# A change to a kernel

A Trainium2 kernel in raw Bass. Each change is traced through the code before it is run; then its result is given, and at the end why.

## The inputs

From the reference program:

~~~python
D_MODEL = 1024
BATCH = 1
SEQ = 256
DEPTH = 1
N_HEADS = 8
HEAD_DIM = 64
ATTN_WIDTH = N_HEADS * HEAD_DIM
ROPE_THETA = 10000.0
MOBA_BLOCK = 256
MOBA_TOPK = 3
Q_CHUNK = 64
SSM_GROUP_SIZE = 16
SSM_GROUPS = 32
SSM_WIDTH = SSM_GROUPS * SSM_GROUP_SIZE
SSM_STATE = 64
DT_MIN = 0.001
DT_MAX = 0.1
IN_WIDTH = SSM_WIDTH + 3 * ATTN_WIDTH + 2 * D_MODEL
N_EXPERTS = 32
TOP_K = 4
D_FF = D_MODEL
SWIGLU_ALPHA = 1.702
SWIGLU_LIMIT = 7.0
MOE_BLOCK = 128
NORM_EPS = 1e-6
NEG_INF = -1e30
DEPTH_2 = 2
NEG_INF_2 = -1e30
TINY = 1e-30
D_FF_2 = 2816
Q_BLOCK = 128
MLA_HEADS = 8
MLA_NOPE = 64
MLA_ROPE = 32
MLA_V = 64
MLA_Q_LORA = 256
MLA_KV_LORA = 128
GLA_HEADS = 4
GLA_DK = 64
GLA_DV = 128
GLA_GATE_RANK = 16
GLA_GATE_TAU = 16.0
GLA_CHUNK = 64
NSA_HEADS = 16
NSA_KV_GROUPS = 4
NSA_HEAD_DIM = 64
NSA_CMP_LEN = 32
NSA_CMP_STRIDE = 16
NSA_CMP_HIDDEN = 128
NSA_SEL_LEN = 64
NSA_TOP_N = 16
NSA_WINDOW = 512
NSA_Q_BLOCK = 64
NSA_FORCE_SCORE = 1e4
HY_IN = sum(HY_SPLITS)
def setup_inputs(seed=0):
    out = dict(first_inputs(seed))
    for name, value in second_inputs(seed + 1).items():
        if name != "x":
            out[name + "_2"] = value
    return out
def setup_inputs(seed=0):
    import zlib
    import numpy as np
    out = dict(_drawn_inputs(seed))
    spreads = {}
    factors = {'ffn_post_g': 3.179,
     'ssm_lam_re': 200.0,
     'b_gate': 8.0,
     'b_up': 8.0,
     'b_down': 8.0,
     'ffn_norm_2': 3.745,
     'mix_norm_2': 3.271,
     'mla_q_norm_2': 8.0,
     'mla_kv_norm_2': 8.0,
     'gla_b_a_2': 3.35,
     'gla_out_norm_2': 7.688,
     'nsa_pos_k_2': 21.42,
     'final_norm_2': 22.846,
     'nsa_pos_v_2': 23.142,
     'ssm_c_re': 4.657}
    for name, (base, spread) in spreads.items():
        noise = np.random.default_rng([zlib.crc32(name.encode()), seed]).standard_normal(out[name].shape)
        drawn = base * np.exp(spread * noise) if base else spread * noise
        out[name] = jnp.asarray(drawn.astype(out[name].dtype))
    for name, factor in factors.items():
        out[name] = (out[name] * factor).astype(out[name].dtype)
    return out
~~~

## The kernel

This version passes the check below. Parts that the changes do not touch are left out, as marked.

~~~python
from contextlib import ExitStack
import numpy as np
import concourse.bass as bass
from concourse import mybir
F32 = mybir.dt.float32
F32R = mybir.dt.float32r
BF16 = mybir.dt.bfloat16
I32 = mybir.dt.int32
ALU = mybir.AluOpType
ACT = mybir.ActivationFunctionType
AX_X = mybir.AxisListType.X
P = 128
S = 256
TT = S // P
D = 1024
KT = D // P
# ... lines 17 to 19 left out
E = 32
# ... lines 21 to 28 left out
MOE_STEPS = 2
MOE_COLS = 512
MOE_PIECE = 4096
# ... lines 32 to 46 left out
SSM_Q = 4
# ... lines 48 to 57 left out
SLOT = STEP_WIDTH
# ... lines 59 to 76 left out
def offsets(table):
    at, out = 0, {}
    for name, width in table:
        out[name] = (at, at + width)
        at += width
    return out, at
PARAM_AT, PARAM_W = offsets(PARAMS)
CONST_AT, CONST_W = offsets(CONSTS)
ANGLE_AT, ANGLE_W = offsets([(n, w) for n, _, _, w in ANGLES])
ADA_GROUP = 2048
ADA_PARTS = ((0, 1, 2), (3, 4, 5), (6, 7))
# ... lines 88 to 96 stand in the diff
 mix_square post_square post_mean post_root
 router_pe router_dve router_exp y_init y_kept tie_loaded bias_loaded
# ... lines 99 to 107 stand in the diff
class Steps:
    def __init__(self, engine, sem):
        self.engine, self.sem, self.n = engine, sem, 0
    def mark(self, instruction):
        instruction.then_inc(self.sem, 1)
        self.n += 1
        return instruction
    def wait(self):
        self.engine.wait_ge(self.sem, self.n)
NSA_ORDER = (2, 0, 1, 3, 4)
# ... lines 118 to 123 stand in the diff
        self.n = self.pair = self.first_n = self.first_pair = None
def plan_ring(sig):
    freed = [None] * 3
    landed = [0] * 3
    plan, order = {}, []
    turn = 0
    def item(name, src, width, done, slot=None):
        nonlocal turn
        if slot is None:
            slot = turn % 3
            turn += 1
        landed[slot] += 16
        plan[name] = Item(src, width, slot, freed[slot], landed[slot])
        order.append(plan[name])
        freed[slot] = done
    def ada(j, slot):
        done = (sig["ada_rows"], j // 3 + 1) if j % 3 == 2 else (sig["ada_ready"], j + 1)
        item(f"ada{j}", ("ada", j), ADA_TAIL if j % 3 == 2 else SLOT, done, slot=slot)
    for j in range(3):
# ... lines 143 to 157 stand in the diff
        item(f"merge{j}", ("merge", j), SLOT, (sig["merge_ready"], 2 * j + 2))
    for j in range(2):
        item(f"w_out{j}", ("w_out", j), 4096, (sig["out_ready"], 2 * j + 2))
    before = list(order)
    freed = [(sig["moe_gu"], len(MOE_PLAN[0].events))] * 3
    order.clear()
# ... lines 164 to 177 left out
    for at, j in enumerate(NSA_ORDER):
# ... lines 179 to 185 left out
def par(k, name, a=None, b=None):
    lo, hi = PARAM_AT[name]
    return k["params"][:, lo + (a or 0):(lo + b if b is not None else hi)]
def con(k, name, a=None, b=None):
    lo, hi = CONST_AT[name]
# ... lines 191 to 202 left out
def cond_vector(k, dve):
# ... lines 204 to 206 left out
    k["vs"].mark(dve.tensor_tensor(k["cond"][:, KT:2 * KT], k["cond"][:, 0:KT], k["cond"][:, 2 * KT:3 * KT], ALU.mult))
# ... lines 208 to 210 left out
    dve.drain().then_inc(s["cond_ready"], 1)
    for name, ahead in (("gu_drained", 2), ("act_ready", 1)):
        dve.drain().then_inc(s[name], ahead)
def ada_tensor(k, pe, j):
    s = k["sig"]
    g, part = divmod(j, 3)
    it = k["plan"][f"ada{j}"]
    bank = k["ps"][(4, 0, 1)[g]]
    pe.wait_ge(k["landed"][it.slot], it.landed)
    for kk, kt in enumerate(ADA_PARTS[part]):
        for c in range(4):
# ... lines 222 to 233 stand in the diff
    if plus:
        lo, hi = plus
        vs.mark(dve.scalar_tensor_tensor(out=r[lo:hi, :], in0=r[lo:hi, :], scalar=1.0, in1=gain[lo:hi, :], op0=ALU.add, op1=ALU.mult))
    if times:
        lo, hi = times
        vs.mark(dve.tensor_tensor(r[lo:hi, :], r[lo:hi, :], gain[lo:hi, :], ALU.mult))
    vs.wait()
    dve.drain().then_inc(s["ada_rows"], 1)
def ada_columns_tensor(k, pe):
    s = k["sig"]
    pe.wait_ge(s["ada_rows"], 1)
    for c in range(4):
        mm = pe.matmul(k["ps"][6][:, 4 * c:4 * c + 4], k["ada_r"][:, 0, c * P:(c + 1) * P], con(k, "ident")[:, 0:P:32], start=True, stop=True)
    mm.then_inc(s["gcol_ready"], 1)
# ... lines 248 to 252 left out
    at = 4 * (kt % 4) + kt // 4
    return k["gcol"][:, at + 2:at + 3], k["gcol"][:, at:at + 1]
def ada_wide_tensor(k, pe, i):
    s = k["sig"]
    g, c = divmod(i, 4)
    bank = 0 if g == 0 else c % 2
    pe.wait_ge(s["ada_rows"], g + 2)
    if i >= 1:
        pe.wait_ge(s["wide_read"], i if g == 0 or c == 0 else i - 1)
    sel = con(k, "ident")[:, 32 * c:32 * c + 1].to_broadcast([P, P])
    pe.matmul(k["ps"][bank][:, :], sel, k["ada_r"][:, g + 1, :], start=True, stop=True).then_inc(s["wide_ready"], 1)
def ada_wide_scalar(k, act, i):
    s = k["sig"]
    g, c = divmod(i, 4)
    bank = 0 if g == 0 else c % 2
    at = (2 + 2 * g) * D + c * 512
    act.wait_ge(s["wide_ready"], i + 1)
    act.activation(k["rows"][:, at:at + 512], k["ps"][bank][:, :], ACT.Copy).then_inc(s["wide_read"], 1)
def angles_vector(k, dve):
    s = k["sig"]
    vs = k["vs"]
# ... lines 274 to 276 left out
    for name, col, freq, w in ANGLES:
        lo, hi = ANGLE_AT[name]
# ... lines 279 to 288 left out
    for part in (PI_HI, PI_MID, PI_LO):
        vs.mark(dve.scalar_tensor_tensor(out=ang, in0=turns, scalar=-part, in1=ang, op0=ALU.mult, op1=ALU.add))
# ... lines 291 to 322 left out
    s, vs = k["sig"], k["vs"]
# ... lines 324 to 359 left out
            ins = dve.tensor_scalar(k["hT"][:, kt, :], k["ps"][b][:, kk * S:(kk + 1) * S], gain, shift, ALU.mult, ALU.add)
# ... lines 361 to 384 left out
    vs = k["vs"]
# ... lines 386 to 398 left out
            ins = dve.tensor_scalar(k["hT"][:, kt, :], turn_bank(k, b)[:, kk * S:(kk + 1) * S], gain[:, kt:kt + 1], None, ALU.mult)
# ... lines 400 to 419 left out
def project_tensor(k, pe, names, base, ncols, src, kts, start, part=None, banks=(0, 1, 2, 3), norm=None):
    s = k["sig"]
    steps = list(part or range(2 * kts * len(names)))
    if norm is not None:
        steps[:2 * KT] = [t * KT + kt for half in range(2) for t in range(TT) for kt in range(half * KT // 2, (half + 1) * KT // 2)]
    for at, m in enumerate(steps):
        (j, t), kt = divmod(m // kts, 2), m % kts
        it = k["plan"][names[j]]
        n = ncols[j]
        u = base + 2 * j + t
        if kt == 0:
            pe.wait_ge(k["landed"][it.slot], it.landed)
            if u - len(banks) >= start:
                pe.wait_ge(s["proj_act"] if t == 0 else s["proj_dve"], (u - len(banks)) // 2 + 1)
        if norm is not None and at == 0:
            pe.wait_ge(s["hT_act"], 2 * norm + 2)
        if norm is not None and at == 2:
            stream_turn_tensor(k, pe, norm, 1)
        if norm is not None and at == KT:
            pe.wait_ge(s["hT_dve"], 2 * norm + 2)
        mm = pe.matmul(k["ps"][banks[u % len(banks)]][:, 0:n], src[:, kt, t * P:(t + 1) * P], k["ring"][it.slot][:, kt * n:(kt + 1) * n], start=kt == 0, stop=kt == kts - 1)
        if kt == kts - 1:
            mm.then_inc(s["proj_ready"], 1)
def project_read(k, eng, t, base, dsts, part=None, banks=(0, 1, 2, 3), norm=None):
    s = k["sig"]
    for j in part or range(len(dsts)):
# ... lines 446 to 449 left out
        bank = k["ps"][banks[u % len(banks)]][:, 0:d.shape[1]]
# ... lines 451 to 456 left out
            eng.tensor_scalar(d, bank, scale, None, ALU.mult).then_inc(s["proj_dve"], 1)
        else:
            eng.tensor_copy(d, bank).then_inc(s["proj_dve"], 1)
def u_tensor(k, pe):
    s = k["sig"]
    it = k["plan"]["w_u"]
# ... lines 463 to 470 left out
def rope_rotate(eng, steps, dst, src, nh, half, cos, sin, tmp):
# ... lines 472 to 474 left out
    lo, hi = src[:, :, 0:half], src[:, :, half:2 * half]
# ... lines 476 to 483 left out
def angle(k, table, name, p=P):
    lo, hi = ANGLE_AT[name]
    return table[0:p, lo:hi]
def ssm_prep_vector(k, dve):
    s, vs, w = k["sig"], k["vs"], k["ssm_small"]
# ... lines 489 to 491 left out
    dt, re, theta, r, sn, cs, thi, tlo, t0, t1, t2, t3, sarg, carg, turns = (c(i) for i in range(15))
# ... lines 493 to 508 left out
def ssm_mix_vector(k, dve):
    s, vs, w = k["sig"], k["vs"], k["ssm_small"]
# ... lines 511 to 514 left out
    t0, t1, t2, t3, sarg, carg = (c(i) for i in range(8, 14))
# ... lines 516 to 553 left out
def ssm_prep_scalar(k, act, part):
    s = k["sig"]
    n = SSM_TILES
    if part == 0:
# ... lines 558 to 563 left out
def ssm_angles(k, dve, q):
# ... lines 565 to 572 stand in the diff
    for jj in range(SSM_Q):
        vs.mark(dve.tensor_scalar(b[:, jj, :], time, state(14, jj), ROUND, ALU.mult, ALU.add))
    vs.wait()
    vs.mark(dve.tensor_scalar(b, b, ROUND, None, ALU.subtract))
    vs.wait()
    for jj in range(SSM_Q):
        vs.mark(dve.scalar_tensor_tensor(out=a[:, jj, :], in0=time, scalar=state(6, jj), in1=b[:, jj, :], op0=ALU.mult, op1=ALU.subtract))
    vs.wait()
    for jj in range(SSM_Q):
        vs.mark(dve.scalar_tensor_tensor(out=a[:, jj, :], in0=time, scalar=state(7, jj), in1=a[:, jj, :], op0=ALU.mult, op1=ALU.add))
    vs.wait()
    vs.mark(dve.tensor_scalar(a, a, 0.5, -0.5, ALU.min, ALU.max))
# ... lines 585 to 591 stand in the diff
    act.wait_ge(s["trig_arg"], q + 1)
    a, b = angles_of(k, q)
    act.activation(k["table"][:, q, 1, :, :], a, ACT.Sin, scale=TURN).then_inc(s["trig_done"], 1)
    act.activation(k["table"][:, q, 0, :, :], b, ACT.Sin, scale=-TURN, bias=k["quarter"][:, 0:1]).then_inc(s["trig_done"], 1)
def ssm_rows(k, j):
    i = j % SSM_ROWS
    if i < 2:
        return k["ssm_r"][:, i, :, :, :]
    at = 4096 + 1024 * (i % 2)
    return k["ring"][i // 2][:, at:at + 1024].rearrange("p (a b c) -> p a b c", a=2, b=2)
def ssm_vector(k, dve, tiles):
    s, vs = k["sig"], k["vs"]
    n = SSM_TILES
# ... lines 605 to 612 stand in the diff
        dve.wait_ge(s["bu_ready"], j + 1)
        vs.mark(dve.tensor_tensor(A[:, :, :], bu, cosb, ALU.mult))
        dve.tensor_tensor(B[:, :, :], bu, sinb, ALU.mult).then_inc(s["bu_read"], 1)
        vs.wait()
        dve.wait_ge(s["bu_read"], j + 1)
        vs.mark(dve.tensor_tensor(A[:, 0, :], A[:, 0, :], B[:, 1, :], ALU.add))
        vs.mark(dve.tensor_tensor(A[:, 1, :], A[:, 1, :], B[:, 0, :], ALU.subtract))
        vs.wait()
        decay = k["ssm_small"][:, 3 * n + j:3 * n + j + 1].to_broadcast([P, S])
        for c in range(2):
            vs.mark(dve.tensor_tensor_scan(B[:, c, :], decay, A[:, c, :], 0.0, ALU.mult, ALU.add))
        vs.wait()
        if j >= SSM_ROWS:
            dve.wait_ge(s["ssm_y_ready"], (j - SSM_ROWS) // SSM_Q + 1)
        R = ssm_rows(k, j)
        vs.mark(dve.tensor_tensor(R[:, 0, :, :], B[:, :, :], cosb, ALU.mult))
        dve.tensor_tensor(R[:, 1, :, :], B[:, :, :], sinb, ALU.mult).then_inc(s["rotated"], 1)
        vs.wait()
        dve.wait_ge(s["rotated"], j + 1)
        if jj == SSM_Q - 1:
            dve.drain().then_inc(s["table_free"], 1)
        if jj == 1 and q >= 1:
            ssm_skip(k, dve, q - 1)
def ssm_skip(k, dve, q):
    s = k["sig"]
    dve.wait_ge(s["ssm_y_ready"], q + 1)
    lo = PARAM_AT["d_skip"][0]
    dve.scalar_tensor_tensor(out=k["ysT"][:, q, :], in0=k["uT"][:, q, :], scalar=k["params"][:, lo + q:lo + q + 1],
                             in1=k["ps"][6 + q % 2][:, 0:S], op0=ALU.mult, op1=ALU.add).then_inc(s["gelu_in"], 1)
def ssm_tensor(k, pe):
    s = k["sig"]
    it = k["plan"]["ssm_b"]
# ... lines 645 to 654 left out
    def outputs(q):
        if q >= 2:
            pe.wait_ge(s["gelu_in"], q - 1)
        if q == 0:
            pe.wait_ge(s["gcol_done"], 1)
            pe.wait_ge(s["ssm_prep_dve"], 2)
        pe.wait_ge(s["rotated"], SSM_Q * (q + 1))
        for n_, (c, trig, part) in enumerate(((0, 0, 0), (1, 1, 1), (2, 0, 1), (2, 1, 0))):
            for jj in range(SSM_Q):
# ... lines 664 to 686 stand in the diff
    it = k["plan"]["w_glu"]
    pe.wait_ge(k["landed"][it.slot], it.landed)
    pe.wait_ge(s["gelu_done"], 4)
    pe.wait_ge(s["proj_act"], 4)
    pe.wait_ge(s["proj_dve"], 4)
# ... lines 692 to 698 left out
def gelu_scalar(k, act, q):
    s = k["sig"]
    act.wait_ge(s["gelu_in"], q + 1)
    act.activation(k["ysT"][:, q, :], k["ysT"][:, q, :], ACT.Gelu_apprx_tanh).then_inc(s["gelu_done"], 1)
# ... lines 703 to 713 left out
        k["vs"].mark(dve.tensor_tensor(y, y, k["ssm_sig"][:, b, :], ALU.mult))
# ... lines 715 to 721 left out
        for src, n, col in pieces:
# ... lines 723 to 732 left out
        src = k["ps"][b % 4][0:n, 0:cols]
# ... lines 734 to 740 left out
    for src, n, col in pieces:
        p = src.shape[0]
        mm = pe.transpose(k["ps"][bank][0:n, col:col + p], src, con(k, "ident")[0:p, 0:p])
# ... lines 744 to 747 left out
    src = k["ps"][bank][0:n, 0:cols]
    eng.wait_ge(s["heads_T"], ready)
    if scalar:
        eng.activation(dst, src, ACT.Copy, scale=gain[0] if gain else 1.0).then_inc(s["heads_T_act"], 1)
# ... lines 752 to 772 left out
        for lo, keys, t in ((0, P, 0), (P, S, 1)):
# ... lines 774 to 812 left out
    s, vs = k["sig"], k["vs"]
# ... lines 814 to 891 left out
        g, at = h // (NSA_H // NSA_G), 3 * h
# ... lines 893 to 902 left out
def merge_tensor(k, pe):
    s = k["sig"]
    pe.wait_ge(s["o_copied"], 4)
    for m in range(4):
        it = k["plan"][f"merge{m}"]
# ... lines 908 to 931 left out
    s, vs = k["sig"], k["vs"]
# ... lines 933 to 935 left out
        vs.mark(dve.tensor_tensor(m, m, k["ps"][2 * (u % 2) + 1][:, :], ALU.mult))
        vs.wait()
        dve.tensor_tensor(k["catT"][:, u, :], m[:, 0:S], m[:, S:2 * S], ALU.add).then_inc(s["merged"], 1)
def out_tensor(k, pe, names, src, nxt=None):
    s = k["sig"]
    for u, (t, half) in enumerate(quarters(True)):
        if nxt is not None and u == 3:
            stream_turn_tensor(k, pe, nxt, 0)
        it = k["plan"][names[half]]
        pe.wait_ge(k["landed"][it.slot], it.landed)
        bank = k["ps"][4 + 2 * half + t]
        for kt in range(KT):
# ... lines 948 to 956 left out
        half, t = divmod(u, 2)
# ... lines 958 to 962 left out
    s, vs = k["sig"], k["vs"]
    def gained(u):
        half, t = divmod(u, 2)
# ... lines 966 to 989 left out
    s, vs = k["sig"], k["vs"]
# ... lines 991 to 999 left out
    for t, half in quarters(True):
        cols = slice(half * 512, (half + 1) * 512)
        dve.scalar_tensor_tensor(out=k["x"][:, t, cols], in0=k["xn"][:, t, cols], scalar=k["ss"][:, 4 + t:5 + t], in1=k["x"][:, t, cols], op0=ALU.mult, op1=ALU.add).then_inc(s["x_ready"], 1)
class Unit:
    def __init__(self, n, p, at, width):
        self.n, self.p, self.at, self.width, self.light = n, p, at, width, width == 32
        self.first = self.last = None
class Event:
    def __init__(self, v, unit, i):
        self.v, self.unit, self.i = v, unit, i
        self.gate_parts = ((0, 2), (1, 3)) if unit.light else ((2 * i,), (2 * i + 1,))
        self.down_parts = (4, 5) if unit.light else (4 + i,)
        self.turn_at = self.down_at = v + 1
        self.begins, self.ends = i == 0, unit.light or i == 1
class Sweep:
    def __init__(self, units, events):
        self.units, self.events = units, events
        self.slots = range(events[0].v, events[-1].v + 3)
        self.at = {e.v: e for e in events}
# ... lines 1019 to 1033 left out
    units, events, plan = [], [], []
    for a in range(MOE_SWEEPS):
        new, done = len(units), len(events)
# ... lines 1037 to 1052 left out
MOE_PLAN = moe_plan()
def moe_stream():
    out, last = [], {}
    for a, plan in enumerate(MOE_PLAN):
# ... lines 1057 to 1080 left out
    at = 16 + 4 * (kt % 4) + kt // 4
    return k["fcol"][:, at:at + 1]
def router_shift(k, kt):
    at = 2 + 4 * (kt % 4) + kt // 4
# ... lines 1085 to 1087 left out
    lo = PARAM_AT["router_w"][0]
# ... lines 1089 to 1091 left out
    for kt in range(KT):
# ... lines 1093 to 1096 left out
    lo = PARAM_AT["router_w"][0]
    for kt in range(KT):
        mm = pe.matmul(k["ps"][3][:, 0:E], router_shift(k, kt).to_broadcast([P, P]), k["params"][:, lo + kt * E:lo + (kt + 1) * E], start=kt == 0, stop=kt == KT - 1)
# ... lines 1100 to 1113 left out
    s, vs = k["sig"], k["vs"]
# ... lines 1115 to 1118 left out
        dve.tensor_copy(k["hT"][:, 0:4, t * P:(t + 1) * P], k["ps"][2 * t][:, :].rearrange("p (a b) -> p a b", a=4)).then_inc(s["hT_dve"], 1)
# ... lines 1120 to 1131 left out
    s, vs = k["sig"], k["vs"]
    xn = k["xn"][:, t, :]
    if part == 0:
        vs.mark(dve.scalar_tensor_tensor(out=xn, in0=k["x"][:, t, :], scalar=k["ss"][:, 4 + t:5 + t], in1=k["rows"][:, 4 * D:5 * D], op0=ALU.mult, op1=ALU.mult))
    else:
        vs.wait()
        dve.tensor_tensor(xn, xn, k["rows"][:, 3 * D:4 * D], ALU.add).then_inc(s["xn_ready"], 1)
# ... lines 1139 to 1153 left out
        for kt in range(KT):
# ... lines 1155 to 1159 left out
        mm = pe.matmul(k["ps"][6][:, t * E:(t + 1) * E], k["lgT"][:, t * P:(t + 1) * P], con(k, "fold"), start=True, stop=True)
    mm.then_inc(s["router_pe"], 1)
    pe.wait_ge(s["router_dve"], ROUTER_DVE["chosen"])
    bank = k["ps"][6]
# ... lines 1164 to 1169 left out
    bank = k["ps"][5]
# ... lines 1171 to 1179 left out
    for kind, rows in enumerate((k["place"], k["wtok"])):
# ... lines 1181 to 1192 left out
        for half in range(2):
# ... lines 1194 to 1196 left out
    s, vs = k["sig"], k["vs"]
# ... lines 1198 to 1202 left out
        vs.mark(dve.scalar_tensor_tensor(out=lg[:, t, :], in0=k["ps"][6][:, t * E:(t + 1) * E], scalar=k["ss"][:, 4 + t:5 + t], in1=k["router_c"][:, :], op0=ALU.mult, op1=ALU.add))
    vs.wait()
    for t in range(TT):
        vs.mark(dve.max(out=k["top8"][:, t, :], in_=lg[:, t, :]))
# ... lines 1207 to 1217 left out
    vs.mark(dve.scalar_tensor_tensor(out=k["level"][:, :, :], in0=cum, scalar=TOP_K + 0.5, in1=k["level"][:, :, :], op0=ALU.is_lt, op1=ALU.mult))
# ... lines 1219 to 1224 left out
    vs.mark(dve.scalar_tensor_tensor(out=k["keys"][0:w, :], in0=k["ps"][6][0:w, 2 * E:3 * E], scalar=float(E), in1=con(k, "tie_row")[0:w, :], op0=ALU.mult, op1=ALU.add))
    vs.mark(dve.scalar_tensor_tensor(out=k["counts"][0:w, 1:2], in0=k["ps"][7][0:w, 0:1], scalar=float(E), in1=con(k, "tie_col")[0:w, :], op0=ALU.mult, op1=ALU.add))
# ... lines 1227 to 1236 left out
        vs.mark(dve.scalar_tensor_tensor(out=k["place"][:, t, :], in0=k["ps"][5][:, t * E:(t + 1) * E], scalar=1.0, in1=k["chosen"][:, t, :], op0=ALU.add, op1=ALU.mult))
    dve.wait_ge(s["router_pe"], ROUTER_PE["order_sum"])
    dve.tensor_copy(k["order"][0:1, :], k["ps"][7][0:1, E:2 * E]).then_inc(s["router_dve"], 1)
# ... lines 1240 to 1265 left out
    s, vs = k["sig"], k["vs"]
    lo, hi = slice(E, 2 * E), slice(2 * E, 3 * E)
# ... lines 1268 to 1282 left out
    for half in range(2):
# ... lines 1284 to 1287 left out
    for half in range(2):
# ... lines 1289 to 1334 left out
    plan = MOE_PLAN[sweep]
# ... lines 1336 to 1339 left out
        for kt in range(KT):
# ... lines 1341 to 1346 left out
        bank = k["ps"][v % 2]
        at = u.n % 2 * MOE_SLOTS
# ... lines 1349 to 1383 left out
        bank = k["ps"][2 + u.n % 2]
# ... lines 1385 to 1412 left out
        for half in range(2):
# ... lines 1414 to 1455 left out
    for half in range(2):
        total = k["total"][:, t, half * 512:(half + 1) * 512]
        ins = dve.tensor_tensor(total, total, k["ps"][base + half][:, :], ALU.add)
# ... lines 1459 to 1461 left out
    plan = MOE_PLAN[sweep]
# ... lines 1463 to 1469 left out
    plan = MOE_PLAN[sweep]
# ... lines 1471 to 1489 left out
        bank = k["ps"][v % 2]
# ... lines 1491 to 1505 left out
    q0 = plan.units[0].n // 2
# ... lines 1507 to 1866 left out
def lora_tensor(k, pe, t):
    s = k["sig"]
    it = k["plan"]["lora"]
# ... lines 1870 to 1874 left out
    for i in range(4):
# ... lines 1876 to 1878 left out
        bank = lora_bank(k, u)
# ... lines 1880 to 1897 left out
def mla_rows(k, eng, steps, t, done, tmp):
    s = k["sig"]
    eng.wait_ge(s["lora_act"], 4)
    eng.wait_ge(s["lora_dve"], 4)
    cos, sin = angle(k, k["cos"], f"m{t}"), angle(k, k["sin"], f"m{t}")
    q = k["mq"][:, t, :].rearrange("p (h x) -> p h x", h=MLA_H)
    rope_rotate(eng, steps, q[:, :, MLA_NOPE:MLA_QK], q[:, :, MLA_NOPE:MLA_QK], MLA_H, MLA_ROPE // 2, cos, sin, tmp)
    kr = k["hya"][:, t, Q_LORA + KV_LORA:Q_LORA + KV_LORA + MLA_ROPE]
    kr1 = kr.unsqueeze(1)
    rope_rotate(eng, steps, kr1, kr1, 1, MLA_ROPE // 2, cos, sin, tmp)
    full = k["mk"][:, t, :].rearrange("p (h x) -> p h x", h=MLA_H)
    kv = k["mkv"][:, t, :].rearrange("p (h x) -> p h x", h=MLA_H)
    steps.mark(eng.tensor_copy(full[:, :, 0:MLA_NOPE], kv[:, :, 0:MLA_NOPE]))
    steps.mark(eng.tensor_copy(full[:, :, MLA_NOPE:MLA_QK], spread(kr, MLA_H)))
    steps.wait()
    eng.drain().then_inc(done, 1)
# ... lines 1914 to 2055 left out
def gla_silu_scalar(k, act, t):
    s = k["sig"]
    act.wait_ge(*((s["proj_act"], HY_BASE // 2 + 4) if t == 0 else (s["proj_dve"], HY_BASE // 2 + 4)))
    act.activation(k["rsig"][:, t, :], k["hyr"][:, t, :], ACT.Sigmoid).then_inc(s["gla_silu"], 1)
def gla_squares_scalar(k, act):
# ... lines 2061 to 2066 left out
    act.wait_ge(s["gla_mean"], 1)
# ... lines 2068 to 2075 stand in the diff
        elif j == 1:
            pe.wait_ge(s["proj_dve"], HY_BASE // 2 + 3)
        elif j == 3:
            pe.wait_ge(s["proj_dve"], HY_BASE // 2 + 4)
        elif j >= 4:
# ... lines 2081 to 2100 left out
def nsa_query_rows(k, eng, steps, t, done, tmp):
    cos, sin = angle(k, k["cos"], f"b{t}"), angle(k, k["sin"], f"b{t}")
    rope_rotate(eng, steps, k["xn"][:, t, :].rearrange("p (h x) -> p h x", h=NSA_H), k["nq"][:, t, :].rearrange("p (h x) -> p h x", h=NSA_H),
                NSA_H, HD // 2, cos, sin, tmp)
    eng.drain().then_inc(done, 1)
def nsa_key_rows(k, eng, steps, t, w, done, tmp):
    cos, sin = angle(k, k["cos"], f"b{t}"), angle(k, k["sin"], f"b{t}")
    kd = k["kd"][:, t, w, :, :, :]
    rows = (k["nkv"], k["nwv"])[w]
    rope_rotate(eng, steps, kd[:, :, 0, :], rows[:, t, 0:NSA_G * HD].rearrange("p (h x) -> p h x", h=NSA_G), NSA_G, HD // 2, cos, sin, tmp)
    steps.mark(eng.tensor_copy(kd[:, :, 1, :], kd[:, :, 0, :]))
    steps.wait()
    eng.drain().then_inc(done, 1)
# ... lines 2114 to 2128 left out
def gates_tensor(k, pe):
    s = k["sig"]
    it = k["plan"]["nsa_c"]
# ... lines 2132 to 2188 left out
def cmp_blocks_vector(k, dve):
    s = k["sig"]
    pos = PARAM_AT["pos_kv"][0]
# ... lines 2192 to 2269 left out
def cmp_hidden_scalar(k, act):
    s = k["sig"]
    act.wait_ge(s["cmp_h"], 1)
    for c in range(2):
        act.activation(k["hidT"][:, c, :], k["ps"][4 + c][:, 0:NSA_G * N_CMP], ACT.Sigmoid).then_inc(s["cmp_sig"], 1)
def cmp_exp_scalar(k, act):
    s = k["sig"]
    for t in range(TT):
        act.wait_ge(s["cmp_arg"], t + 1)
        act.activation(k["cp"][:, t, :, 0:N_CMP], k["cp"][:, t, :, 0:N_CMP], ACT.Exp).then_inc(s["cmp_exp"], 1)
def program(nc, src, out):
    ctx = ExitStack()
    with ctx:
        def sem(name):
            return ctx.enter_context(nc.semaphore(name))
        k = {"src": src}
# ... lines 2286 to 2291 stand in the diff
        def place(stack, name, shape, dt=F32):
# ... lines 2293 to 2299 left out
        ring = [place(ctx, f"slot{i}", [P, SLOT]) for i in range(3)]
        place(ctx, "x", [P, TT, D])
# ... lines 2302 to 2474 left out
        def _(sp):
            def stream(items):
                for it in items:
# ... lines 2478 to 2483 stand in the diff
            sp.dma_start(k["posi"][:, :], src["pos"]).then_inc(s["small_loaded"], 16)
            sp.dma_start(k["consts"][:, :], src["consts"]).then_inc(s["small_loaded"], 16)
            sp.dma_start(k["params"][:, :], src["params"]).then_inc(s["small_loaded"], 16)
            sp.dma_start(k["x"][:, :, :], src["x"].rearrange("o (t p) d -> p (o t) d", p=P)).then_inc(s["x_loaded"], 16)
            stream(before)
            sp.wait_ge(s["merged"], KT)
            sp.dma_start(f["b_down"][0:E, :], src["b_down"]).then_inc(s["tie_loaded"], 16)
            for j in range(3):
                sp.dma_start(f["b_gu"][j * E:(j + 1) * E, :], src["b_gu"]).then_inc(s["bias_loaded"], 16)
            sweeps_sync(f, sp)
            stream(after)
            sp.wait_ge(s["out_ready"], 12)
            sp.dma_start(k["final_row"][:, :], src["final_norm"]).then_inc(s["final_loaded"], 16)
            for t in range(TT):
                sp.wait_ge(k["sig"]["xn_ready"], 2 * 8 + t + 1)
# ... lines 2499 to 2501 left out
        def _(act):
# ... lines 2503 to 2508 left out
            act.wait_ge(s["x_loaded"], 16)
            act.drain().then_inc(s["x_ready"], 2)
# ... lines 2511 to 2516 left out
            act.wait_ge(s["proj_ready"], 1)
# ... lines 2518 to 2536 stand in the diff
            attend_scalar(f, act, moba, HD ** -0.5)
# ... lines 2538 to 2596 left out
        def _(dve):
# ... lines 2598 to 2603 left out
            ssm_prep_vector(f, dve)
# ... lines 2605 to 2638 stand in the diff
            attend_vector(f, dve, moba, HD ** -0.5)
# ... lines 2640 to 2655 left out
            gla_gate_vector(second, dve)
# ... lines 2657 to 2663 stand in the diff
            gla_state_vector(second, dve)
# ... lines 2665 to 2692 left out
            nsa_read(third, dve, 1, 1)
# ... lines 2694 to 2713 stand in the diff
            out_add_vector(third, dve, 8, 0)
# ... lines 2715 to 2722 left out
        def _(pe):
            s = k["sig"]
            for name, ahead in (("down_done", 2),):
                pe.drain().then_inc(s[name], ahead)
            norm_turn_tensor(k, pe, 0)
            pe.wait_ge(s["cond_ready"], 1)
            for j in range(3):
                ada_tensor(f, pe, j)
            ada_columns_tensor(f, pe)
            pe.wait_ge(s["hT_act"], 2)
# ... lines 2733 to 2739 stand in the diff
            attend_tensor(f, pe, moba)
# ... lines 2741 to 2743 left out
            pe.wait_ge(s["gcol_done"], 2)
# ... lines 2745 to 2790 left out
            project_tensor(third, pe, [f"nsa{j}" for j in NSA_ORDER], NSA_BASE, [512] * 5, k["hT"], KT, NSA_BASE, part=range(2 * KT), norm=6)
            nsa_project_tensor(third, pe, 1, 0)
            pe.wait_ge(s["proj_act"], NSA_BASE // 2 + 1)
            pe.wait_ge(s["proj_dve"], NSA_BASE // 2 + 1)
# ... lines 2795 to 2799 left out
            cmp_blocks_tensor(third, pe)
# ... lines 2801 to 2808 stand in the diff
            turn_one(third, pe, turns[4], 5)
# ... lines 2810 to 2814 left out
            nsa_turned(third, pe, 4)
# ... lines 2816 to 2823 stand in the diff
            nsa_project_tensor(third, pe, 4, 1)
# ... lines 2825 to 2832 stand in the diff
                nsa_turned(third, pe, 9)
            attend_tensor(third, pe, nsa, (s["cmp_kT_read"], 2), window_keys)
# ... lines 2835 to 2838 left out
        def _(pool):
            s = k["sig"]
# ... lines 2841 to 2852 stand in the diff
    return np.concatenate([p.reshape(P, -1) for p in parts], axis=1)
# ... lines 2854 to 2856 left out
def on_rows(a, rows=P):
# ... lines 2858 to 2860 left out
def expert_pieces(gate, up, down_):
# ... lines 2862 to 2864 left out
    rows = down_.reshape(n, MOE_STEPS, 4, P, D).transpose(0, 1, 3, 2, 4).reshape(n, MOE_STEPS, P, MOE_PIECE)
# ... lines 2866 to 2901 left out
def layout(a):
# ... lines 2903 to 2936 left out
    rows = lambda v: np.repeat(v.reshape(4, 512), 32, axis=0)
# ... lines 2938 to 2959 left out
    part = [hy[:, cut[i]:cut[i + 1]] for i in range(8)]
# ... lines 2961 to 2968 left out
    part = [ns[:, cut[i]:cut[i + 1]] for i in range(8)]
# ... lines 2970 to 2976 left out
def kernel(**inputs):
# ... lines 2978 to 2981 left out
    src = {n: nc.dram_tensor(f"in_{n}", v.shape, mybir.dt.from_np(v.dtype), kind="ExternalInput").ap() for n, v in arrays.items()}
# ... lines 2983 to 2986 left out
~~~

## The check

Each version is built for the chip and then run in the instruction-level simulator with its race detector on. The run must end, and the outputs must be finite and agree with the reference within bounds. A version can fail by a data race, a semaphore race, a deadlock, NaN or inf, wrong values, a read of memory that it has not written, or a refusal by the build. The simulator fills memory that was never written with NaN and refuses most reads of bytes that still belong to an earlier tile.

## Change 1, to the kernel above

~~~diff
--- before.py
+++ after.py
@@ -88,9 +88,9 @@
 ADA_TAIL = 2 * ADA_GROUP + 2 * 512
 HYA = Q_LORA + KV_LORA + MLA_ROPE + GLA_RANK
 SIGNALS = """small_loaded step_dve step_act step_pool phase_end
- cond_loaded x_loaded cond_sig cond_ready ada_ready ada_rows gcol_ready gcol_done wide_ready wide_read
+ cond_loaded x_loaded cond_sig cond_ready ada_ready ada_rows ada_landed1 ada_landed2 qkv_landed qkv_half gcol_ready gcol_done wide_ready wide_read
  sumsq meansq root xn_ready xT_ready hT_act hT_dve x_ready
- proj_ready proj_act proj_dve rope_dve
+ proj_ready proj_act proj_dve rows_dve rows_pool
  ssm_prep_act ssm_prep_dve trig_arg trig_done table_free bu_ready bu_read rotated ssm_y_ready gelu_in gelu_done glu_ready glu_sig
  heads_T heads_T_act heads_T_dve score_ready negmax exp_done p_norm pT_ready pT_copied o_ready o_copied
  merge_ready merge_sig merged
@@ -99,9 +99,9 @@
  moe_bias
  moe_ones moe_weighed moe_xe moe_xe_read moe_wT moe_wT_read moe_gu moe_gate moe_sig moe_step moe_act moe_hid moe_hid_read moe_down moe_y moe_share moe_added moe_done
  gu_ready gu_drained sig_ready act_ready down_done ffn_w_hi ffn_w_lo ffn_down_hi ffn_down_lo actT_ready actT_hi
- angles_ready lora_ready lora_act lora_dve lora_sq lora_mean lora_root lora_n mla_dve mla_pool
+ angles_ready lora_ready lora_act lora_dve lora_sq lora_mean lora_root lora_n
  gla_pre gla_abs gla_soft gla_arg gla_exp gla_ready gla_kdec gla_kdec_read gla_kv gla_state gla_A gla_A_read gla_o gla_sq gla_mean gla_root gla_silu gla_out
- nsa_dve nsa_pool gate_in gate_sig cmp_blk cmp_h cmp_sig cmp_hid cmp_kv cmp_k cmp_kT cmp_kT_read cmp_score cmp_arg cmp_exp cmp_p cmp_pT
+ gate_in gate_sig cmp_blk cmp_h cmp_sig cmp_hid cmp_kv cmp_k cmp_kT cmp_kT_read cmp_score cmp_arg cmp_exp cmp_p cmp_pT
  out_ready final_loaded stored""".split()
 ROUTER_PE = {n: i + 1 for i, n in enumerate(["folded 0", "folded 1", "router_ready", "places_ready 1", "places_ready 2", "order_sum", "weights_T", "sorted_sum"])}
 ROUTER_DVE = {n: i + 1 for i, n in enumerate(["folded_read 0", "folded_read 1", "chosen", "router_in", "keys_ready", "order_ready", "weights_ready", "flag_ready", "weights_T_done", "sorted_done"])}
@@ -118,6 +118,9 @@
 class Item:
     def __init__(self, src, width, slot, free, landed):
         self.src, self.width, self.slot, self.free, self.landed = src, width, slot, free, landed
+class Part:
+    def __init__(self, src, lo, width, slot, at, free, sem, landed):
+        self.src, self.lo, self.width, self.slot, self.at, self.free, self.sem, self.landed = src, lo, width, slot, at, free, sem, landed
 class Batch:
     def __init__(self, q, k, v, out, first=True, last=True, gate=None, cmp=None):
         self.q, self.k, self.v, self.out, self.first, self.last, self.gate, self.cmp = q, k, v, out, first, last, gate, cmp
@@ -143,15 +146,27 @@
         ada(j, j)
     item("w_u", ("w_in", 0), 4096, (sig["proj_ready"], 2), slot=0)
     item("ssm_b", ("ssm_b", 0), 4096, (sig["ssm_y_ready"], SSM_TILES // SSM_Q), slot=1)
-    item("w_qkv0", ("w_in", 1), 4096, (sig["proj_ready"], 4), slot=2)
-    ada(3, 0)
-    item("w_qkv1", ("w_in", 2), 4096, (sig["proj_ready"], 6), slot=2)
-    ada(4, 0)
-    ada(5, 0)
-    ada(6, 0)
-    item("w_qkv2", ("w_in", 3), 4096, (sig["proj_ready"], 8), slot=2)
-    ada(7, 0)
-    ada(8, 0)
+    sems = {(0, 0): sig["slot0"], (0, 1): sig["ada_landed1"], (0, 2): sig["ada_landed2"], (2, 0): sig["slot2"], (2, 1): sig["qkv_landed"]}
+    held = {(0, 0): freed[0], (0, 1): freed[0], (0, 2): freed[0], (2, 0): freed[2], (2, 1): freed[2]}
+    count = {at: landed[at[0]] if at[1] == 0 else 0 for at in sems}
+    def part(name, src, lo, width, slot, sub, done):
+        count[slot, sub] += 16
+        plan[name] = Part(src, lo, width, slot, 2048 * sub, held[slot, sub], sems[slot, sub], count[slot, sub])
+        order.append(plan[name])
+        held[slot, sub] = done
+    def qkv(h):
+        part(f"qkv{h}", ("w_in", 1 + h // 2), 2048 * (h % 2), 2048, 2, h % 2, (sig["qkv_half"], h + 1))
+    def ada_step(i):
+        g, kt = divmod(i, KT)
+        n = next(p for p in range(3) if kt in ADA_PARTS[p])
+        part(f"step{i}", ("ada", 3 * (g + 1) + n), ADA_GROUP * ADA_PARTS[n].index(kt), ADA_GROUP, 0, (i + g) % 3, (sig["ada_ready"], 3 + i + 1))
+    def ada_tail(g):
+        part(f"tail{g}", ("ada", 3 * g + 2), 2 * ADA_GROUP, 2 * 512, 0, (9 * g - 1) % 3, (sig["ada_rows"], g + 1))
+    for what in ("q0 q1 s0 s1 s2 s3 s4 s5 q2 s6 s7 t1 q3 s8 s9 q4 s10 s11 s12 s13 q5 s14 s15 t2").split():
+        {"q": qkv, "s": ada_step, "t": ada_tail}[what[0]](int(what[1:]))
+    for slot in (0, 2):
+        landed[slot] = count[slot, 0]
+    freed[0], freed[2] = (sig["ada_rows"], 3), (sig["qkv_half"], 5)
     item("w_glu", ("w_glu", 0), 2048, (sig["glu_ready"], 2), slot=2)
     turn = 0
     for j in range(4):
@@ -222,12 +237,27 @@
             at = kk * ADA_GROUP + c * 512
             mm = pe.matmul(bank[32 * c:32 * c + 32, :], k["cond"][:, KT + kt:KT + kt + 1].to_broadcast([P, 32]), k["ring"][it.slot][:, at:at + 512], start=kt == 0, stop=kt == KT - 1)
     mm.then_inc(s["ada_ready"], 1)
+def ada_step_tensor(k, pe, i):
+    s = k["sig"]
+    g, kt = divmod(i, KT)
+    it = k["plan"][f"step{i}"]
+    bank = k["ps"][g]
+    pe.wait_ge(it.sem, it.landed)
+    for c in range(4):
+        at = it.at + c * 512
+        mm = pe.matmul(bank[32 * c:32 * c + 32, :], k["cond"][:, KT + kt:KT + kt + 1].to_broadcast([P, 32]), k["ring"][it.slot][:, at:at + 512], start=kt == 0, stop=kt == KT - 1)
+    mm.then_inc(s["ada_ready"], 1)
 def ada_vector(k, dve, g):
     s, vs = k["sig"], k["vs"]
-    it = k["plan"][f"ada{3 * g + 2}"]
+    if g == 0:
+        it, at = k["plan"]["ada2"], 2 * ADA_GROUP
+    else:
+        it = k["plan"][f"tail{g}"]
+        at = it.at
+        dve.wait_ge(it.sem, it.landed)
     r, bank = k["ada_r"][:, g, :], k["ps"][(4, 0, 1)[g]]
-    bias, gain = (k["ring"][it.slot][:, 2 * ADA_GROUP + i * 512:2 * ADA_GROUP + (i + 1) * 512] for i in range(2))
-    dve.wait_ge(s["ada_ready"], 3 * g + 3)
+    bias, gain = (k["ring"][it.slot][:, at + i * 512:at + (i + 1) * 512] for i in range(2))
+    dve.wait_ge(s["ada_ready"], 3 + KT * g)
     vs.mark(dve.tensor_tensor(r, bank, bias, ALU.add))
     vs.wait()
     plus, times = (((64, 128), None), (None, (0, 64)), ((0, 64), (64, 128)))[g]
@@ -565,8 +595,8 @@
     s, vs, n = k["sig"], k["vs"], SSM_TILES
     time = con(k, "time")
     a, b = angles_of(k, q)
-    if q >= 2:
-        dve.wait_ge(s["trig_done"], 2 * q - 2)
+    if q == 2:
+        dve.wait_ge(s["trig_done"], 2)
     def state(i, jj):
         at = i * n + q * SSM_Q + jj
         return k["ssm_small"][:, at:at + 1]
@@ -585,7 +615,13 @@
     vs.wait()
     dve.scalar_tensor_tensor(out=b, in0=a, scalar=0.25, in1=a, op0=ALU.is_gt, op1=ALU.subtract).then_inc(s["trig_arg"], 1)
 def angles_of(k, q):
-    scratch = k["ssm_r"][:, :, :, :, :].rearrange("p a b c d -> p a (b c) d") if q % 2 == 0 else k["rows"][:, 0:2 * D].rearrange("p (a b d) -> p a b d", a=2, b=SSM_Q)
+    if q == 1:
+        scratch = k["rows"][:, 0:2 * D]
+    elif q == 3:
+        scratch = k["ring"][2][:, 4096:6144]
+    else:
+        scratch = k["ssm_r"][:, :, :, :, :].rearrange("p a b c d -> p (a b c d)")
+    scratch = scratch.rearrange("p (a b d) -> p a b d", a=2, b=SSM_Q)
     return scratch[:, 0, :, :], scratch[:, 1, :, :]
 def ssm_trig_scalar(k, act, q):
     s = k["sig"]
@@ -605,8 +641,8 @@
     A, B = k["ssm_a"], k["ssm_b"]
     for j in tiles:
         q, jj = divmod(j, SSM_Q)
-        if j == 0:
-            dve.wait_ge(s["trig_done"], 8)
+        if jj == 0:
+            dve.wait_ge(s["trig_done"], 6 if q < 3 else 8)
         cosb = spread(k["table"][:, q, 0, jj, :], 2)
         sinb = spread(k["table"][:, q, 1, jj, :], 2)
         bu = k["ps"][4 + j % 2][:, :].rearrange("p (a b) -> p a b", a=2)
@@ -664,23 +700,32 @@
                 j = SSM_Q * q + jj
                 mm = pe.matmul(k["ps"][6 + q % 2][32 * jj:32 * jj + 32, 0:S], k["c_mix"][:, c, 32 * j:32 * j + 32], ssm_rows(k, j)[:, trig, part, :], start=n_ == 0, stop=n_ == 3)
         mm.then_inc(s["ssm_y_ready"], 1)
-    def project(lo, hi):
-        project_tensor(k, pe, ["w_qkv0", "w_qkv1", "w_qkv2"], 2, [512] * 3, k["hT"], KT, 2, range(lo, min(hi, 6 * KT)), (2, 3))
+    def project(m):
+        j, at = divmod(m, 2 * KT)
+        half, t, kt = at // KT, at // 4 % 2, at // KT * 4 + at % 4
+        it = k["plan"][f"qkv{2 * j + half}"]
+        u = 2 + 2 * j + t
+        if at % KT == 0:
+            pe.wait_ge(it.sem, it.landed)
+        if kt == 0 and j >= 1:
+            pe.wait_ge(s["proj_act"] if t == 0 else s["proj_dve"], j + 1)
+        lo = it.at + (kt % 4) * 512
+        mm = pe.matmul(k["ps"][2 + u % 2][:, :], k["hT"][:, kt, t * P:(t + 1) * P], k["ring"][it.slot][:, lo:lo + 512], start=kt == 0, stop=kt == KT - 1)
+        if kt == KT - 1:
+            mm.then_inc(s["proj_ready"], 1)
+        if at % KT == KT - 1:
+            pe.drain().then_inc(s["qkv_half"], 1)
     inputs(0)
-    project(0, 2 * KT)
     for j in range(SSM_TILES):
         if j + 1 < SSM_TILES:
             inputs(j + 1)
-        if j in (1, 3, 5, 8, 10, 12):
-            ada_tensor(k, pe, 3 + (1, 3, 5, 8, 10, 12).index(j))
-        if 2 <= j < 8:
-            project(16 + 3 * (j - 2), min(16 + 3 * (j - 1), 32))
-        elif j >= 10:
-            project(32 + 3 * (j - 10), 32 + 3 * (j - 9))
-        if j in (7, 9, 11, 13):
-            ada_wide_tensor(k, pe, (j - 7) // 2)
+        for m in range(3 * j, 3 * j + 3):
+            project(m)
         if j >= SSM_Q and j % SSM_Q == 0:
             outputs(j // SSM_Q - 1)
+        if 10 <= j < 14:
+            ada_wide_tensor(k, pe, j - 10)
+        ada_step_tensor(k, pe, j)
     outputs(SSM_TILES // SSM_Q - 1)
     for i in range(4, 8):
         ada_wide_tensor(k, pe, i)
@@ -2068,8 +2113,8 @@
     act.activation(k["small"][:, 16:24], k["small"][:, 16:24], ACT.Sqrt).then_inc(s["gla_root"], 1)
 def mla_turn_tensor(k, pe):
     s = k["sig"]
-    pe.wait_ge(s["mla_dve"], 1)
-    pe.wait_ge(s["mla_pool"], 1)
+    pe.wait_ge(s["rows_dve"], 3)
+    pe.wait_ge(s["rows_pool"], 1)
     for j, pieces in enumerate(mla_turn_jobs(k)[0]):
         if j == 0:
             pe.wait_ge(s["proj_act"], HY_BASE // 2 + 4)
@@ -2286,6 +2331,7 @@
         k["sig"] = {n: sem(n) for n in SIGNALS}
         k["landed"] = [sem(f"landed{i}") for i in range(3)]
         k["moe_landed"] = [sem(f"moe_landed{i}") for i in range(MOE_RING)]
+        k["sig"]["slot0"], k["sig"]["slot2"] = k["landed"][0], k["landed"][2]
         k["plan"], before, after = plan_ring(k["sig"])
         k["banks"] = ctx.enter_context(nc.psum_tensor("bank", [P, 8, 512], F32))
         k["ps"] = [k["banks"][:, i, :] for i in range(8)]
@@ -2478,6 +2524,9 @@
                     if it.free is not None:
                         sp.wait_ge(*it.free)
                     name, i = it.src
+                    if isinstance(it, Part):
+                        sp.dma_start(k["ring"][it.slot][:, it.at:it.at + it.width], src[name][i, :, it.lo:it.lo + it.width]).then_inc(it.sem, 16)
+                        continue
                     sp.dma_start(k["ring"][it.slot][:, 0:it.width], src[name][i, :, 0:it.width]).then_inc(k["landed"][it.slot], 16)
             s = k["sig"]
             sp.dma_start(f["cond"][:, 2 * KT:3 * KT], src["c"]).then_inc(s["cond_loaded"], 16)
@@ -2518,19 +2567,17 @@
             act.activation(f["uT"][:, 0:2, :].rearrange("p a b -> p (a b)"), k["ps"][0][:, :], ACT.Copy).then_inc(s["proj_act"], 1)
             ssm_trig_scalar(f, act, 2)
             ssm_trig_scalar(f, act, 3)
-            act.wait_ge(s["trig_done"], 8)
             project_read(f, act, 0, 2, qkv_dst, (0,), (2, 3))
             gelu_scalar(f, act, 0)
             project_read(f, act, 0, 2, qkv_dst, (1,), (2, 3))
-            ada_wide_scalar(f, act, 0)
             gelu_scalar(f, act, 1)
-            for i in range(1, 4):
+            for i in range(4):
                 ada_wide_scalar(f, act, i)
             project_read(f, act, 0, 2, qkv_dst, (2,), (2, 3))
             gelu_scalar(f, act, 2)
+            gelu_scalar(f, act, 3)
             for i in range(4, 8):
                 ada_wide_scalar(f, act, i)
-            gelu_scalar(f, act, 3)
             glu_scalar(f, act)
             end_phase(k, act, 2)
             turn_read(f, act, qk_reads, 0, 0)
@@ -2605,34 +2652,34 @@
             norm_rows_vector(k, dve, 0)
             angles_vector(f, dve)
             ssm_angles(f, dve, 0)
+            ssm_angles(f, dve, 1)
             ada_vector(f, dve, 0)
             ada_columns_vector(f, dve)
             first_norm_vector(f, dve)
-            ssm_angles(f, dve, 1)
             ssm_mix_vector(f, dve)
             dve.drain().then_inc(s["ssm_prep_dve"], 1)
+            ssm_angles(f, dve, 2)
             k["vs"].mark(dve.tensor_copy(k["mask_b"][:, 0, :], con(k, "causal")))
             k["vs"].mark(dve.tensor_copy(k["mask_b"][:, 1, :], con(k, "ident")))
             dve.wait_ge(s["proj_ready"], 2)
             dve.tensor_copy(f["uT"][:, 2:4, :].rearrange("p a b -> p (a b)"), k["ps"][1][:, :]).then_inc(s["proj_dve"], 1)
-            ssm_angles(f, dve, 2)
+            ssm_vector(f, dve, range(0, 3))
             ssm_angles(f, dve, 3)
-            ssm_vector(f, dve, range(0, 2))
+            ssm_vector(f, dve, range(3, 6))
             project_read(f, dve, 1, 2, qkv_dst, (0,), (2, 3))
-            ssm_vector(f, dve, range(2, 6))
+            ssm_vector(f, dve, range(6, 9))
             ada_vector(f, dve, 1)
-            ssm_vector(f, dve, range(6, 9))
+            ssm_vector(f, dve, range(9, 11))
             project_read(f, dve, 1, 2, qkv_dst, (1,), (2, 3))
-            ssm_vector(f, dve, range(9, 13))
+            ssm_vector(f, dve, range(11, 16))
+            ssm_skip(f, dve, 3)
             ada_vector(f, dve, 2)
-            ssm_vector(f, dve, range(13, 16))
-            ssm_skip(f, dve, 3)
             project_read(f, dve, 1, 2, qkv_dst, (2,), (2, 3))
             for t in range(TT):
                 dve.wait_ge(*((s["proj_act"], 3) if t == 0 else (s["proj_dve"], 3)))
                 rope_rotate(dve, k["vs"], k["xn"][:, t, :].rearrange("p (h x) -> p h x", h=16), f["qk"][:, t, :].rearrange("p (h x) -> p h x", h=16), 16, 32,
                             angle(k, k["cos"], f"a{t}"), angle(k, k["sin"], f"a{t}"), f["tmp_dve_mix"])
-                dve.drain().then_inc(s["rope_dve"], 1)
+                dve.drain().then_inc(s["rows_dve"], 1)
             ssm_gate_vector(f, dve)
             end_phase(k, dve, 2)
             turn_read(f, dve, qk_reads, 0, 1)
@@ -2657,7 +2704,7 @@
             hy_read(second, dve, 1, 1)
             for t in range(TT):
                 lora_read(second, dve, 1, t)
-            mla_rows(second, dve, k["vs"], 1, s["mla_dve"], second["tmp_dve"])
+            mla_rows(second, dve, k["vs"], 1, s["rows_dve"], second["tmp_dve"])
             hy_read(second, dve, 1, 2)
             turned_copy(second, dve, False, gla_heads(second, 0)[1], 4, HY_T + 5)
             gla_keys_vector(second, dve)
@@ -2694,20 +2741,20 @@
             cmp_hidden_vector(third, dve)
             nsa_read(third, dve, 1, 2)
             dve.wait_ge(s["proj_dve"], NSA_BASE // 2 + 3)
-            nsa_query_rows(third, dve, k["vs"], 1, s["nsa_dve"], k["tmp_dve"])
+            nsa_query_rows(third, dve, k["vs"], 1, s["rows_dve"], k["tmp_dve"])
             cmp_heads_vector(third, dve)
             nsa_turn_read(third, dve, 3, 4)
             nsa_turn_read(third, dve, 5, 4)
             cmp_turn_vector(third, dve)
             nsa_read(third, dve, 1, 3)
             dve.wait_ge(s["proj_dve"], NSA_BASE // 2 + 4)
-            nsa_key_rows(third, dve, k["vs"], 1, 0, s["nsa_dve"], k["tmp_dve"])
+            nsa_key_rows(third, dve, k["vs"], 1, 0, s["rows_dve"], k["tmp_dve"])
             cmp_weights_vector(third, dve)
             nsa_turn_read(third, dve, 7, 4)
             cmp_shares_vector(third, dve)
             nsa_read(third, dve, 1, 4)
             dve.wait_ge(s["proj_dve"], NSA_BASE // 2 + 5)
-            nsa_key_rows(third, dve, k["vs"], 1, 1, s["nsa_dve"], k["tmp_dve"])
+            nsa_key_rows(third, dve, k["vs"], 1, 1, s["rows_dve"], k["tmp_dve"])
             nsa_turn_read(third, dve, 9, 1)
             attend_vector(third, dve, nsa, HD ** -0.5)
             ffn_weights_low(k, dve, 3, 0, 0)
@@ -2733,7 +2780,7 @@
             pe.wait_ge(s["hT_dve"], 2)
             u_tensor(f, pe)
             ssm_tensor(f, pe)
-            pe.wait_ge(s["rope_dve"], 2)
+            pe.wait_ge(s["rows_dve"], 2)
             end_phase(k, pe, 2)
             turn_tensor(f, pe, qk_jobs, 0)
             turned(k, pe, 4)
@@ -2801,8 +2848,8 @@
             nsa_project_tensor(third, pe, 2, 1)
             cmp_heads_tensor(third, pe)
             nsa_project_tensor(third, pe, 3, 0)
-            pe.wait_ge(s["nsa_pool"], 1)
-            pe.wait_ge(s["nsa_dve"], 1)
+            pe.wait_ge(s["rows_pool"], 2)
+            pe.wait_ge(s["rows_dve"], 4)
             turn_one(third, pe, turns[2], 5)
             turn_one(third, pe, turns[3], 4)
             nsa_turned(third, pe, 2)
@@ -2816,8 +2863,8 @@
             nsa_turned(third, pe, 5)
             cmp_score_tensor(third, pe)
             nsa_project_tensor(third, pe, 4, 0)
-            pe.wait_ge(s["nsa_pool"], 2)
-            pe.wait_ge(s["nsa_dve"], 2)
+            pe.wait_ge(s["rows_pool"], 3)
+            pe.wait_ge(s["rows_dve"], 5)
             turn_one(third, pe, turns[6], 5)
             turn_one(third, pe, turns[7], 4)
             cmp_weights_tensor(third, pe)
@@ -2825,8 +2872,8 @@
             nsa_turned(third, pe, 6)
             nsa_turned(third, pe, 7)
             def window_keys():
-                pe.wait_ge(s["nsa_pool"], 3)
-                pe.wait_ge(s["nsa_dve"], 3)
+                pe.wait_ge(s["rows_pool"], 4)
+                pe.wait_ge(s["rows_dve"], 6)
                 turn_one(third, pe, turns[8], 0)
                 turn_one(third, pe, turns[9], 1)
                 nsa_turned(third, pe, 8)
@@ -2841,12 +2888,12 @@
             for each in (k, f, second, third):
                 each["pos"] = Steps(pool, s["step_pool"]) if each is k else k["pos"]
             end_phase(k, pool, 2)
-            mla_rows(second, pool, k["pos"], 0, s["mla_pool"], second["tmp_pool"])
+            mla_rows(second, pool, k["pos"], 0, s["rows_pool"], second["tmp_pool"])
             pool.wait_ge(s["proj_act"], NSA_BASE // 2 + 3)
-            nsa_query_rows(third, pool, k["pos"], 0, s["nsa_pool"], third["tmp_pool"])
+            nsa_query_rows(third, pool, k["pos"], 0, s["rows_pool"], third["tmp_pool"])
             for w in range(2):
                 pool.wait_ge(s["proj_act"], NSA_BASE // 2 + 4 + w)
-                nsa_key_rows(third, pool, k["pos"], 0, w, s["nsa_pool"], third["tmp_pool"])
+                nsa_key_rows(third, pool, k["pos"], 0, w, s["rows_pool"], third["tmp_pool"])
 def by_tile(w):
     return w.reshape(w.shape[0] // P, P, w.shape[1]).transpose(1, 0, 2)
 def flat(*parts):
~~~

### Trace

1. The diff in order.
   - SIGNALS: adds `ada_landed1`, `ada_landed2`, `qkv_landed`, `qkv_half`, `rows_dve` and `rows_pool`; drops the rope, mla and nsa row names.
   - `Part`: a sub-slot item with its own semaphore.
   - `plan_ring`: slot 0 is cut into three 2048-column parts and slot 2 into two.
   - `ada_step_tensor`: one k-tile per step, bank `ps[g]`. `ada_vector` takes its tail from `tail{g}`.
   - `ssm_angles`/`angles_of`: q=1 scratch is `rows`, q=3 is `ring[2][:, 4096:6144]`, q=0 and q=2 are `ssm_r`; only q=2 waits.
   - `ssm_vector`: waits `trig_done` 6 for q<3, else 8.
   - `project`: half-slots, t interleaved, a drain increments `qkv_half`.
   - Scalar, vector and tensor bodies: reordered, and `act.wait_ge(s["trig_done"], 8)` removed.
   - Row semaphores merged, counts 3 to 6 on Vector and 1 to 4 on Pool.

2. Is slot 0's rotation consistent? Steps 0..7 use (i+0)%3 = 0,1,2,0,1,2,0,1 and tail1 uses 8%3 = 2. Steps 8..15 use (i+1)%3 = 0,1,2,0,1,2,0,1 and tail2 uses 17%3 = 2. Each holder is the previous occupant: s3 waits `ada_ready` 4 (s0), tail1 waits 9 (s5), s10 waits `ada_rows` 2 (tail1), tail2 waits 17 (s13). For (0,0) the count starts at 32 after ada0 and w_u, so s0 lands at 48; sub 1 starts at 16. Each semaphore has one transfer in flight, because the next waits for its consumer. The Trainium skill asks for exactly that: an intermediate count of overlapping DMAs proves nothing.

3. Slot 2: q0 and q1 wait `ada_rows` 1, which follows the last read of ada2. q2 waits `qkv_half` 1, q3 waits 2, q4 waits 3, q5 waits 4. `w_glu` is 2048 wide, touches only sub 0, and waits 5, when q4 has been consumed. The next full user of slot 2 waits `glu_ready` 2, after q5. Slot 0's next user waits `ada_rows` 3. The overlap suspicion closes.

4. Do the matmul indices cover everything? at=0..3 gives t=0, kt 0..3; at=4..7 gives t=1, kt 0..3; at=8..11 gives t=0, kt 4..7; at=12..15 gives t=1, kt 4..7. Weight offset `it.at + (kt % 4) * 512` agrees with source columns 2048*(h%2). `start` falls on kt 0 and `stop` on kt 7, in banks 2 and 3 for the two t values, so interleaving clears no other group's written bits. `proj_ready` goes u=2 at m=11, u=3 at m=15.

5. Can the queues block each other?
   - First trips: PE j=0 does inputs 0 and 1, m 0..2 and step 0; s0 needs `proj_ready` 2, already raised by `u_tensor`.
   - PE j=5 reaches m=16, needing q2, queued after s5. s5 needs `ada_ready` 6 (step 2), and q2 needs m=7, at j=2.
   - m=20 at j=6 waits `proj_dve` 2; Vector reads after tile 5, and m=15 came at j=5.
   - PE j=8 needs q3, behind t1, which needs step 5.
   - PE j=10 needs s10, behind `ada_rows` 2. Vector gives it after tile 8, whose input PE issued at j=7.
   - PE j=11 needs `wide_read` 1, behind gelu 1, which needs skip 1 in tile 9.
   - PE j=12, m=36 needs `proj_dve` 3, given after tile 10, with m=31 issued at j=10.
   - Last trips: m=40 at j=13 needs q5, behind s13, which waits for step 10. Step 15 precedes `outputs(3)`, so `ada_vector(2)` gets 3+16 = 19. Gelu 3 needs only skip 3, no wide step.
   No cycle appears.

6. Banks: steps g=0 write `ps[0]`, g=1 `ps[1]`. `ada_wide_tensor` 0..3 write `ps[0]` after `ada_rows` 2, so after its read. For i=5, bank 1 follows `ada_rows` 3. Step 0 follows Scalar's read of `ps[0]` only through waits in `ssm_tensor` whose lines are left out; inputs(0) consumes that `uT`, so the true dependency points to such a wait. No fault shown.

7. Merged row counts: Vector makes 2 rope, 1 mla and 3 nsa increments, so waits 2, 3, 4, 5, 6 match. Pool makes 1+1+2, so waits 1, 2, 3, 4 match. Each is raised by one engine's drains in order.

8. Scratch: q=0 and q=2 share `ssm_r`. `ssm_angles(2)` waits `trig_done` 2, so both Sin reads of q=0 are complete. Tiles 0 and 1 write `ssm_r` after `trig_done` 6, which covers q=2. The wide copies start at 2D, past q=1's `rows[:, 0:2D]`. State 14, 6 and 7 lie outside the columns 8..13 that `ssm_mix_vector` uses.

9. What of q=3 in `ring[2][:, 4096:6144]`? ada2's bias and gain sat at 4096..5119 and Vector has read them in `ada_vector(0)`. The q parts stop at 4096. But `ssm_rows` returns `k["ring"][i // 2][:, at:at + 1024]` with `at = 4096 + 1024 * (i % 2)`. i=2,3 give `ring[1]`; i=4,5 give exactly `ring[2][4096:6144]`. The line setting `SSM_ROWS` is left out. The subscript `i // 2` only varies if i reaches 4, which points to six rows rather than four.

10. With six rows, Vector runs tiles 0..2, then `ssm_angles(3)`, then tiles 3..5. Tile 4 has q=1, jj=0, and waits `trig_done` 6. Trig 3 raises 7 and 8 after reading halves a (4096..5119) and b (5120..6143). `j >= SSM_ROWS` is false at 4, so no `ssm_y_ready` wait. Tile 4 writes R over 4096..5119 and tile 5 over 5120..6143.

11. Does another path order it? Tile 4 needs `bu_ready` 5, from PE j=3; PE's first wait on Scalar work after trig 3 is `proj_act` 2 at m=16, at j=5. That is after inputs(6), so it orders neither tile 4 nor tile 5. Vector's `project_read` comes after tile 5. The old code waited for 8 before tile 0, and that order is gone. Scalar's Sin reads and Vector's row writes are then unordered, whichever usually wins in time. With four rows, `ring[2]` would never be a row and this would close.

12. Weighing: ring rotation, counts, banks and queue order hold. The exposed access is tile 4's write against trig 3's read of `ring[2]`, resting on the row count implied by `i // 2`. The forecast is a data race there; if only four rows exist, the version should pass.

Verdict before the run: it fails with a data race (chance of passing: 42 in 100).

### Result

The version failed with a data race.

~~~text
RaceCondition: Single-core race (core 0)
WRITE(slot2) without proper synchronization with prior op READ(slot2) which is Activation instruction #22, but this WRITE is only synchronized with Activation instructions through #21.
Prior Instruction I-7832 : ACT Activation wait:S[trig_arg]>=4 out=[dt.float32@table_set+7168:[[8192, 128], [1, 1024]]] in=[dt.float32@slot2_set+4096:[[6144, 128], [1, 1024]], 0, 6.283185, 0] func=ActivationFunctionType.Sin  update:S[trig_done]++1
Current Instruction I-11996 : DVE TensorTensor wait:S[step_dve]>=151 out=[dt.float32@slot2_set+4096:[[6144, 128], [1, 512]]] in=[dt.float32@work_set+512:[[2560, 128], [1, 512]], dt.float32@table_set+2048:[[8192, 128], [0, 2], [1, 256]]] op=AluOpType.mult  update:S[step_dve]++1
~~~

## Why change 1 failed

Another version passed the same check. Against the failing version:

~~~diff
--- before.py
+++ after.py
@@ -642,7 +642,7 @@
     for j in tiles:
         q, jj = divmod(j, SSM_Q)
         if jj == 0:
-            dve.wait_ge(s["trig_done"], 6 if q < 3 else 8)
+            dve.wait_ge(s["trig_done"], 6 if q == 0 else 8)
         cosb = spread(k["table"][:, q, 0, jj, :], 2)
         sinb = spread(k["table"][:, q, 1, jj, :], 2)
         bu = k["ps"][4 + j % 2][:, :].rearrange("p (a b) -> p a b", a=2)
~~~

The read is Scalar's Sin over half `a` of q=3. Its output offset 7168 is 3 * 2048 + 1024, and it is the seventh `trig_done` increment. Its input is half `a` of `k["ring"][2][:, 4096:6144]`, the new q=3 scratch in `angles_of`. The write has input table+2048, so q=1, jj=0: tile 4 storing `R[:, 0, :, :]` at slot2+4096. `ssm_rows` gives that address for i=4, so at least five rows exist.

The change waits `6 if q < 3 else 8`. Tile 4 therefore waits only for 6, which is Scalar instruction #21, while the Sin is #22. The old code waited for 8 before tile 0, and its q=3 scratch was in `rows`. Nothing printed that precedes tile 4 waits for the seventh or eighth increment.

The repair's `6 if q == 0 else 8` makes tile 4 wait for both q=3 reads. Tiles 0 to 3 store their rows only in `ssm_r` and `ring[1]`, so 6 is enough there. It is a cure.

The deciding rule, from the Trainium skill's overview page, is that engines are ordered only by semaphores. A chip has the same unordered overwrite, and a late Sin would read rotated rows. Tile 3's work probably hides it in most runs; not run.

The trace in hindsight. Steps 9 to 11 decided it: they found that `ssm_rows` at i=4 is the q=3 scratch, that tile 4 waits only for 6, and that PE's later `proj_act` wait orders nothing in time. The message names exactly that write and read. Step 9 inferred six rows from `i // 2` because the `SSM_ROWS` line is left out; the write at slot2+4096 settles at least five. Step 6 rested on left-out lines of `ssm_tensor` for Scalar's read of `ps[0]`; the pass of the next version shows no fault there in the simulator. Ring rotation, queue order and row counts are unchanged in the passing version, which ends without deadlock. The trace named no second fault.

To carry over. When scratch moves into a buffer that later tiles reuse as rows, and one early wait is split into per-tile waits, list the first tile that writes each scratch address and check that its own wait count, or that of an earlier wait on its engine, covers the other engine's last read there.
